# A change to a kernel

A Trainium2 kernel in Tile for eight cores. Each change is traced through the code before it is run; then its result is given, and at the end why.

## The inputs

From the reference program:

~~~python
D_MODEL = 1024
BATCH = 1
SEQ = 256
DEPTH = 2
ATTN_HEADS = 8
HEAD_DIM = 64
ATTN_WIDTH = ATTN_HEADS * HEAD_DIM
CONV_GROUPS = 8
CONV_WIDTH = D_MODEL - ATTN_WIDTH
CONV_KERNEL = 31
MIX_IN = 3 * ATTN_WIDTH + 2 * CONV_WIDTH
ROPE_THETA = 10000.0
MOBA_BLOCK = 256
MOBA_TOPK = 3
MOBA_Q_CHUNK = 32
PEER_HEADS = 8
PEER_NKEYS = 128
PEER_EXPERTS = PEER_NKEYS * PEER_NKEYS
PEER_QDIM = 256
PEER_HALF = PEER_QDIM // 2
PEER_TOPK = 16
PEER_TOK_CHUNK = 128
DEEPNORM_ALPHA = (2 * DEPTH) ** 0.25
DEEPNORM_BETA = (8 * DEPTH) ** -0.25
LN_EPS = 1e-5
kernel_name = "hymba_moba_conformer_peer_deepnorm"
_drawn_inputs = setup_float32
def setup_float32(seed: int = 0) -> dict:
    key = jax.random.key(0)
    ks = jax.random.split(key, 16)
    f32 = jnp.float32
    x = jax.random.normal(ks[0], (BATCH, SEQ, D_MODEL), f32)
    col_scale = jnp.concatenate([
        jnp.ones((2 * ATTN_WIDTH,), f32),
        jnp.full((ATTN_WIDTH,), DEEPNORM_BETA, f32),
        jnp.ones((2 * CONV_WIDTH,), f32)])
    w_in = jax.random.normal(ks[1], (DEPTH, D_MODEL, MIX_IN), f32) * D_MODEL ** -0.5 * col_scale
    conv_w = jax.random.normal(ks[2], (DEPTH, CONV_KERNEL, CONV_WIDTH), f32) * CONV_KERNEL ** -0.5
    conv_b = 0.01 * jax.random.normal(ks[3], (DEPTH, CONV_WIDTH), f32)
    conv_ln_g = 1.0 + 0.01 * jax.random.normal(ks[4], (DEPTH, CONV_WIDTH), f32)
    conv_ln_b = 0.01 * jax.random.normal(ks[5], (DEPTH, CONV_WIDTH), f32)
    w_out = jax.random.normal(ks[6], (DEPTH, D_MODEL, D_MODEL), f32) * D_MODEL ** -0.5 * DEEPNORM_BETA
    ln1_g = 1.0 + 0.01 * jax.random.normal(ks[7], (DEPTH, D_MODEL), f32)
    ln1_b = 0.01 * jax.random.normal(ks[8], (DEPTH, D_MODEL), f32)
    peer_wq = jax.random.normal(ks[9], (DEPTH, D_MODEL, PEER_HEADS * PEER_QDIM), f32) * D_MODEL ** -0.5
    peer_keys = jax.random.normal(ks[10], (DEPTH, PEER_HEADS, 2, PEER_NKEYS, PEER_HALF), f32) * PEER_HALF ** -0.5
    peer_u = jax.random.normal(ks[11], (DEPTH, PEER_EXPERTS, D_MODEL), f32) * D_MODEL ** -0.5
    peer_v = jax.random.normal(ks[12], (DEPTH, PEER_EXPERTS, D_MODEL), f32) * DEEPNORM_BETA
    ln2_g = 1.0 + 0.01 * jax.random.normal(ks[13], (DEPTH, D_MODEL), f32)
    ln2_b = 0.01 * jax.random.normal(ks[14], (DEPTH, D_MODEL), f32)
    return {"x": x, "w_in": w_in, "conv_w": conv_w, "conv_b": conv_b,
            "conv_ln_g": conv_ln_g, "conv_ln_b": conv_ln_b, "w_out": w_out,
            "ln1_g": ln1_g, "ln1_b": ln1_b, "peer_wq": peer_wq, "peer_keys": peer_keys,
            "peer_u": peer_u, "peer_v": peer_v, "ln2_g": ln2_g, "ln2_b": ln2_b}
def setup_float32(seed=0):
    import zlib
    import numpy as np
    out = dict(_drawn_inputs(seed))
    spreads = {}
    factors = {'conv_b': 2.841, 'conv_ln_g': 3.419, 'conv_ln_b': 3.476}
    for name, (base, spread) in spreads.items():
        noise = np.random.default_rng([zlib.crc32(name.encode()), seed]).standard_normal(out[name].shape)
        drawn = base * np.exp(spread * noise) if base else spread * noise
        out[name] = __import__('jax').numpy.asarray(drawn.astype(out[name].dtype))
    for name, factor in factors.items():
        out[name] = (out[name] * factor).astype(out[name].dtype)
    return out
def setup_inputs():
    return {k: jnp.asarray(v).astype(jnp.bfloat16) for k, v in setup_float32(0).items()}
~~~

## The kernel

This version passes the check below. Parts that the changes do not touch are left out, as marked.

~~~python
import contextlib
import numpy as np
import concourse.bass as bass
from concourse import mybir
from concourse.masks import make_causal_mask, make_identity
F32 = mybir.dt.float32
BF16 = mybir.dt.bfloat16
F16 = mybir.dt.float16
I32 = mybir.dt.int32
ALU = mybir.AluOpType
ACTF = mybir.ActivationFunctionType
AX = mybir.AxisListType
P = 128
NC = 8
T = 256
TL = 32
KD = 8
ALPHA = 4.0 ** 0.25
EPS = 1e-5
NEG = -3.0e38
CORES = ("core_a", "core_b", "hbm")
def input_shard_spec():
    return {
        "conv_w": (None, None, CORES),
        "conv_b": (None, CORES),
        "peer_wq": (None, None, CORES),
        "peer_keys": (None, CORES, None, None, None),
        "peer_u": (None, CORES, None),
        "peer_v": (None, CORES, None),
    }
def _rope_tables():
    pos = np.arange(T, dtype=np.float32)
    inv = np.power(np.float32(10000.0), -np.arange(0, 64, 2, dtype=np.float32) / np.float32(64))
    ang = pos[None, :] * inv[:, None]
    c, s = np.cos(ang), np.sin(ang)
    cos = np.concatenate([c, c], 0)
    sin = np.concatenate([-s, s], 0)
    tab = np.zeros((P, 2, T), np.float16)
    tab[:64, 0], tab[64:, 0] = cos * 0.125, cos
    tab[:64, 1], tab[64:, 1] = sin * 0.125, sin
    return tab
def kernel(tc, ins, outs):
    nc = tc.nc
    V, S, G, PE, SP = nc.vector, nc.scalar, nc.gpsimd, nc.tensor, nc.sync
# ... lines 45 to 47 left out
    SYNC = mybir.DependencyInfo(mybir.DependencyClass.Sync, mybir.DependencyReason.DATA)
    es = contextlib.ExitStack()
    with es:
        pool = lambda name, bufs: es.enter_context(tc.sbuf_pool(name=name, bufs=bufs))
        cst = pool("cst", 1)
        xch = pool("xch", 1)
        wk = pool("wk", 1)
        wk2 = pool("wk2", 2)
# ... lines 56 to 58 left out
        ps = es.enter_context(tc.psum_pool(name="ps", bufs=8))
        es.enter_context(tc.manual_schedule())
        cvd = xch.tile([P, 4, TL], F16, name="cvd")
        mxa = xch.tile([P, 4, TL], F16, name="mxa")
        x1d = xch.tile([P, NC, KD, TL], F16, name="x1d")
        tkd = [xch.tile([16, NC, 3, 16], BF16, name=f"tkd{j}") for j in range(2)]
        gd = [xch.tile([P, NC, 16, 16], BF16, name=f"gd{j}") for j in range(2)]
        yd = [xch.tile([P, 1024], BF16, name=f"yd{j}") for j in range(2)]
# ... lines 67 to 69 left out
        wo = wk.tile([P, NC, 1024], BF16, name="wo")
        x_sb = wk.tile([P, 2, 1024], BF16, name="x_sb", tag="gs0")
        SP.dma_start(out=x_sb[:, 0, :], in_=x_in[0, 0:P, :])
        S.dma_start(out=x_sb[:, 1, :], in_=x_in[0, P:2 * P, :])
        S.preload_act_table_set("natural_log_exp_and_others")
        cprm = cst.tile([64, 2, 64], BF16, name="cprm")
        S.dma_start(out=cprm[0:62, 0, :], in_=ins["conv_w"].rearrange("l t c -> (l t) c"))
        S.dma_start(out=cprm[62:64, 0, :], in_=ins["conv_b"][:, :])
        prm = cst.tile([80, P], BF16, name="prm")
# ... lines 79 to 84 left out
        def load_win(l):
            w = wk.tile([P, KD, 576], BF16, name="w_in_t")
            src = w_in[l].rearrange("(k p) c -> p k c", p=P)
            def one(j, c0):
                return lambda: SP.dma_start(out=w[:, :, c0:c0 + 64], in_=src[:, :, bass.ds(pid * 64 + 512 * j, 64)])
            return w, [one(j, c0) for j, c0 in ((4, 384), (3, 256), (0, 0), (1, 64), (2, 512))]
        def prep_win(w, part):
            if part == 0:
                V.tensor_copy(out=w[:, :, 448:512], in_=w[:, :, 384:448])
                V.tensor_copy(out=w[:, :, 320:384], in_=w[:, :, 256:320])
                return
            src = w[:, :, 0:128].rearrange("p k (g h d) -> p k g h d", g=2, h=2)
            dst = w[:, :, 128:256].rearrange("p k (g h d) -> p k g h d", g=2, h=2)
            for h in range(2):
                for g in range(2):
                    V.tensor_copy(out=dst[:, :, g, h, :], in_=src[:, :, g, 1 - h, :])
# ... lines 101 to 104 left out
        rope = cst.tile([P, 2, T], F16, name="rope")
        SP.dma_start(out=rope[:], in_=rope_d[:])
        LQ = []
        def fill(n, inst=None):
            for i in range(n):
                if not LQ:
                    return
                d = LQ.pop(0)()
                if i == 0 and inst is not None:
                    tc.add_manual_dep(d.ins, inst.ins.name, SYNC, reason="pace the prefetch")
        def q_wo(l):
            t = wo
            def one(h, q):
                return lambda: SP.dma_start(
                    out=t[:, 4 * (1 - h) + q, :],
                    in_=w_out[l, 512 * h:512 * h + 512, :].rearrange("(r q p) d -> q r p d", r=NC, q=4)[q])
            LQ.extend(one(h, q) for h in (1, 0) for q in range(4))
        wq_t, ky_t, us, vs = {}, {}, {0: [], 1: []}, {0: [], 1: []}
        def q_wq(l):
            wq_t[l] = t = wk.tile([P, KD, T], BF16, name="wq")
            ky_t[l] = ky = wk.tile([P, 2, P], BF16, name="ky")
            src = ins["peer_wq"][l].rearrange("(k p) c -> p k c", p=P)
            LQ.append(lambda: SP.dma_start(out=ky[:], in_=ins["peer_keys"][l, 0].rearrange("c k d -> k c d")))
            LQ.append(lambda: SP.dma_start(out=t[:, 0:4], in_=src[:, 0:4]))
            LQ.append(lambda: SP.dma_start(out=t[:, 4:8], in_=src[:, 4:8]))
        def q_u(l, a, b):
            def one(e):
                def f():
                    if l == 0 and e >= 8:
                        t = p_v.tile([P, 1024], BF16, name="vt")
                    else:
                        t = p_unat.tile([P, 1024], BF16, name="un")
                    us[l].append(t)
                    return SP.dma_start(out=t[:], in_=ins["peer_u"][l, e * P:(e + 1) * P, :])
                return f
            LQ.extend(one(e) for e in range(a, b))
        def q_v(l, a=0, b=16):
            def one(e):
                def f():
                    t = p_v.tile([P, 1024], BF16, name="vt")
                    vs[l].append(t)
                    return SP.dma_start(out=t[:], in_=ins["peer_v"][l, e * P:(e + 1) * P, :])
                return f
            LQ.extend(one(e) for e in range(a, b))
        q_wo(0)
        q_wq(0)
        q_u(0, 0, 16)
        fill(3)
        for i, n in enumerate(("ln1_g", "ln1_b", "ln2_g", "ln2_b")):
            SP.dma_start(out=prm[16 * i:16 * i + 16, :], in_=ins[n].rearrange("l (k c) -> (l k) c", c=P))
        fill(5)
        wsrc = cst.tile([P, 256], BF16, name="wsrc")
        V.memset(wsrc[:], 0.0)
        ident = cst.tile([P, P], BF16, name="ident")
        make_identity(nc, ident[:])
        cmask = cst.tile([P, P], BF16, name="cmask")
        make_causal_mask(nc, cmask[:], mask_val=-1e30)
        i2 = cst.tile([P, P], BF16, name="i2")
        G.tensor_copy(out=i2[:], in_=ident[:])
        G.tensor_copy(out=i2[0:64, 64:128], in_=ident[0:64, 0:64])
        G.tensor_copy(out=i2[64:128, 0:64], in_=ident[64:128, 64:128])
        ones_d = cst.tile([P, P], BF16, name="ones_d")
        G.memset(ones_d[:], 1.0 / 1024.0)
        ones_c = cst.tile([P, P], BF16, name="ones_c")
        G.memset(ones_c[:], 1.0 / 512.0)
        epst = cst.tile([P, 1], F32, name="epst")
        G.memset(epst[:], EPS)
        onet = cst.tile([P, 1], F32, name="onet")
        G.memset(onet[:], 1.0)
        U = wk.tile([P, 30 + T], F16, name="U")
        G.memset(U[:], 0.0)
        cc = es.enter_context(tc.collective(
            replica_groups=[list(range(8))],
            shared_outs=[cvd[:], mxa[:], x1d[:], tkd[0][:], tkd[1][:], gd[0][:], gd[1][:],
                         yd[0][:], yd[1][:]], sems=24))
        cpt = cst.tile([P, 64], F32, name="cpt")
        def build_w2(l):
            w2 = cst.tile([P, 16], BF16, name=f"w2_{l}")
            V.memset(w2[:], 0.0)
            V.tensor_copy(out=w2[0:64, 0:16], in_=cpt[0:64, 31 * l:31 * l + 31:2])
            V.tensor_copy(out=w2[64:128, 0:15], in_=cpt[64:128, 31 * l + 1:31 * l + 31:2])
            return w2
        def diag(eng, D, w2, a, b):
            eng.tensor_tensor(out=D[:, a:b], in0=i2[:].unsqueeze(1).to_broadcast([P, b - a, P]),
                              in1=w2[:, a:b].unsqueeze(2).to_broadcast([P, b - a, P]), op=ALU.mult)
        def warm(n, cols=256):
            if n:
                wt = ps.tile([P, 512], F32, name="wt", tag="ps")
                for _ in range(n):
                    PE.matmul(wt[:, 0:cols], lhsT=ident[:], rhs=wsrc[:, 0:cols], start=True, stop=True)
        xT0 = wk.tile([P, NC, KD, TL], BF16, name="xT0", tag="gs1")
        warm(11)
        V.tensor_copy(out=cprm[:, 1, :], in_=cprm[:, 0, :])
        tpx = [ps.tile([P, 2, T], BF16, name="tpx", tag="ps") for _ in range(4)]
        for a in range(2):
            for k in range(KD):
                PE.transpose(tpx[k // 2][:, k % 2, a * P:(a + 1) * P], x_sb[:, a, k * P:(k + 1) * P], ident[:])
            if a == 0:
                pt2 = ps.tile([P, 512], BF16, name="pt2", tag="ps")
# ... lines 204 to 212 left out
        V.tensor_copy(out=w0[:, :, 320:384], in_=w0[:, :, 256:320])
        D0 = cst.tile([P, 16, P], BF16, name="convD")
# ... lines 215 to 217 left out
        iota_k = cst.tile([P, P], I32, name="iota_k")
        G.iota(iota_k[:], pattern=[[1, P]], base=0, channel_multiplier=0)
        iota_2 = cst.tile([P, P, 2], BF16, name="iota_2")
        G.iota(iota_2[:], pattern=[[1, P], [0, 2]], base=0, channel_multiplier=0,
               allow_small_or_imprecise_dtypes=True)
        iota_i = cst.tile([P, 16, 16], BF16, name="iota_i")
# ... lines 224 to 226 left out
        io = cst.tile([P, 60], I32, name="io")
# ... lines 228 to 230 left out
        selM = cst.tile([P, 16], BF16, name="selM")
        prt = cst.tile([P, 80], F32, name="prt")
        ident_a = cst.tile([P, P], F16, name="ident_a")
        eyem = cst.tile([P, KD, 4], BF16, name="eyem")
        blk = cst.tile([64, 64], F32, name="blk")
        gts = []
        def load_g4():
            g4 = wk.tile([4, 512], BF16, name="g4", tag="wq")
            gts.append(g4)
            for i, n in enumerate(("ln2_g", "ln2_b")):
                d = SP.dma_start(out=g4[:, i * T:(i + 1) * T], in_=ins[n][1].rearrange("(a c) -> a c", c=T))
            return d
        def final_consts():
            G.tensor_scalar(out=ident_a[:], in0=ident[:], scalar1=ALPHA, scalar2=None, op0=ALU.mult)
            G.memset(eyem[:], 0.0)
            for a in range(4):
                G.memset(eyem[:, 2 * a:2 * a + 2, a:a + 1], 1.0)
            tb = wk.tile([64, 16], F32, name="tb")
            V.tensor_reduce(out=tb[:], in_=ident[0:64, 0:64].rearrange("p (t b) -> p t b", b=4), axis=AX.X, op=ALU.add)
            V.tensor_scalar(out=blk[:].rearrange("p (t b) -> p t b", b=4),
                            in0=tb[:].unsqueeze(2).to_broadcast([64, 16, 4]), scalar1=1.0 / 1024.0, scalar2=None, op0=ALU.mult)
            sel4 = wk.tile([4, 16, 4], BF16, name="sel4")
            V.tensor_copy(out=sel4[:], in_=ident[0:4, 0:4].unsqueeze(1).to_broadcast([4, 16, 4]))
            return sel4
        lnp = prt[:, 0:64].rearrange("p (a l k) -> p a l k", a=4, l=2)
        def late_params():
            pt = ps.tile([P, 512], BF16, name="pt", tag="ps")
            PE.transpose(pt[:, 0:80], prm[:], ident[0:80, 0:80])
            V.tensor_copy(out=prt[:], in_=pt[:, 0:80])
            with nc.allow_low_precision("sums of one nonzero term"):
                V.tensor_reduce(out=selM[:], in_=ident[:].rearrange("p (r t) -> p t r", r=NC), axis=AX.X, op=ALU.add)
        res = wk2.tile([P, KD, TL], F32, name="rn")
        def bc_t(ap, n):
            return ap.unsqueeze(1).to_broadcast([ap.shape[0], n, ap.shape[1]])
        def bc_k(ap, n, m=TL):
            return ap.unsqueeze(2).to_broadcast([ap.shape[0], n, m])
        def norm(x, st, g, b, out_t, n, nm, mid=None, m=TL, pl=None):
            pl = pl or wk
            xc = x[1]
            sm = pl.tile([P, m], F32, name="sm" + nm)
            V.tensor_copy(out=sm[:], in_=st[:, 0, :])
            yield
            msq = pl.tile([P, m], F32, name="msq" + nm)
            V.tensor_tensor(out=msq[:], in0=sm[:], in1=sm[:], op=ALU.mult)
            yield
            var = pl.tile([P, m], F32, name="var" + nm)
            V.tensor_tensor(out=var[:], in0=st[:, 1, :], in1=msq[:], op=ALU.subtract)
            lv = pl.tile([P, m], F32, name="lv" + nm)
            S.activation(out=lv[:], in_=var[:], func=ACTF.Ln, bias=epst[:, 0:1])
            rs = pl.tile([P, m], F32, name="rs" + nm)
            S.activation(out=rs[:], in_=lv[:], func=ACTF.Exp, scale=-0.5)
            yield
            V.tensor_tensor(out=xc[:], in0=x[0][:], in1=bc_t(sm[:], n), op=ALU.subtract)
            yield
            V.tensor_tensor(out=xc[:], in0=xc[:], in1=bc_k(g, n, m), op=ALU.mult)
            if mid:
                mid()
            yield
            V.tensor_tensor(out=xc[:], in0=xc[:], in1=bc_t(rs[:], n), op=ALU.mult)
            yield
            return V.tensor_tensor(out=out_t[:], in0=xc[:], in1=bc_k(b, n, m), op=ALU.add)
        def ln_a(h):
            hq = wk2.tile([P, 2, KD, 16], BF16, name="hq")
            S.activation(out=hq[:, 1], in_=h[:], func=ACTF.Square)
            V.tensor_copy(out=hq[:, 0], in_=h[:])
            return hq
        def ln_b(hq):
            st = ps.tile([P, 2, 16], F32, name="st", tag="ps")
            for k in range(KD):
                PE.matmul(st[:], lhsT=ones_d[:], rhs=hq[:, :, k, :], start=k == 0, stop=k == KD - 1)
            return st
        def ln_c(h, st, l, which, rn, send):
            xb = wk2.tile([P, KD, 16], F16, name="xb")
            x_i = yield from norm((h, h), st, lnp[:, 2 * which, l, :], lnp[:, 2 * which + 1, l, :], xb, KD, "d", m=16, pl=wk2)
            send(xb, x_i)
            yield
            G.tensor_tensor(out=rn, in0=h[:], in1=bc_k(lnp[:, 2 * which + 1, l, :], KD, 16), op=ALU.add)
        def run(*gens):
            gens = list(gens)
            while gens:
                for g in list(gens):
                    try:
                        next(g)
                    except StopIteration:
                        gens.remove(g)
        sem_i = [0]
        def exchange(dst, src, load=0, after=None, **kw):
            sem = cc.sems[sem_i[0]]
            sem_i[0] += 1
            inc = cc.remote_dma_broadcast_einops(dst, src, remote_sem=sem, **kw)
            cc.wait_inc(sem, inc, acquire=[dst])
            fill(load, after)
        uTs = {0: [], 1: []}
        pend = []
        def bgE(n=99, mode="AV"):
            for i in range(min(n, len(pend))):
                l, tp = pend.pop(0)
                uT = p_uT.tile([P, KD, P], BF16, name="uT")
                (S.copy if mode[i % len(mode)] == "A" else V.tensor_copy)(out=uT[:], in_=tp[:])
                uTs[l].append(uT)
        done_u = {0: 0, 1: 0}
        def bgT(l, n):
            for _ in range(n):
                e = done_u.get(l, 16)
                if e >= 16:
                    return
                done_u[l] += 1
                while len(us[l]) <= e:
                    fill(1)
                tp = ps.tile([P, KD, P], BF16, name="tpu", tag="ps")
                for k in range(KD):
                    PE.transpose(tp[:, k, :], us[l][e][:, k * P:(k + 1) * P], ident[:])
                pend.append((l, tp))
        wfs = {}
        def fold_t(l):
            wq, ky = wq_t[l], ky_t[l]
            tpk = ps.tile([P, 2, P], BF16, name="tpk", tag="ps")
            for hf in range(2):
                PE.transpose(tpk[:, hf, :], ky[:, hf, :], ident[:])
            tpq = []
            for hf in range(2):
                tp = ps.tile([P, 1024], BF16, name="tpq", tag="ps")
                for k in range(KD):
                    PE.transpose(tp[:, k * P:(k + 1) * P], wq[:, k, hf * P:(hf + 1) * P], ident[:])
                tpq.append(tp)
            return tpk, tpq
        def fold_e(tpk, tpq):
            kyT = wk.tile([P, 2, P], BF16, name="kyT")
            wqT = wk.tile([P, 2, 1024], BF16, name="wqT")
            V.tensor_copy(out=kyT[:], in_=tpk[:])
            S.copy(out=wqT[:, 0, :], in_=tpq[0][:])
            V.tensor_copy(out=wqT[:, 1, :], in_=tpq[1][:])
            return wqT, kyT
        late = []
        def fold_m(l, wqT, kyT, a=0, b=4, eng="AVAV"):
            if a == 0:
                wfs[l] = wk.tile([P, KD, T], F16, name="wf")
            for i in range(a, b):
                fp = ps.tile([P, 2, T], F32, name="fp", tag="ps")
                for kk in range(2):
                    k = 2 * i + kk
                    for hf in range(2):
                        PE.matmul(fp[:, kk, hf * P:(hf + 1) * P], lhsT=wqT[:, hf, k * P:(k + 1) * P],
                                  rhs=kyT[:, hf, :], start=True, stop=True)
                ev = lambda f=(S.copy if eng[i] == "A" else V.tensor_copy), i=i, fp=fp: f(
                    out=wfs[l][:, 2 * i:2 * i + 2, :], in_=fp[:])
                if eng[i] == "L":
                    late.append(ev)
                else:
                    ev()
        pjs = {}
        def proj_j(c0, j):
            if j == 0:
                pjs[c0] = ps.tile([P, T], F32, name="pj", tag="ps")
            o = pjs[c0][:].rearrange("p (r j t) -> p j r t", r=NC, j=2)[:, j]
            for k in range(KD):
                PE.matmul(o, lhsT=w[:, k, c0:c0 + P], rhs=xv[:, j, :, k, :], start=k == 0, stop=k == KD - 1)
        eg = wk.tile([P, T], F32, name="eg")
        def part(ap, j):
            return ap if j is None else ap.rearrange("p (r j t) -> p j r t", r=NC, j=2)[:, j]
        def gate_s(j, g_ps):
            e = part(eg[:], j)
            S.activation(out=e, in_=part(g_ps[:], j), func=ACTF.Exp, scale=-1.0)
            S.activation(out=e, in_=e, func=ACTF.Ln, bias=onet[:, 0:1])
            S.activation(out=e, in_=e, func=ACTF.Exp, scale=-1.0)
        def gate_u(j, a_ps):
            for p0, c0 in ((0, 30), (64, 29)):
                V.tensor_tensor(out=part(U[p0:p0 + 64, c0:c0 + T], j), in0=part(a_ps[p0:p0 + 64, :], j),
                                in1=part(eg[p0:p0 + 64, :], j), op=ALU.mult)
        def relay_j(xk, j):
            V.tensor_copy(out=xk[:].rearrange("p k (r j t) -> p j k r t", r=NC, j=2)[:, j],
                          in_=xv[:, j].rearrange("p r k t -> p k r t"))
        LD = dict(conv=4, attn=8, x1=(0, 12), tk=(5, 4), g=(7, 5), y=(6, 5), x2=(1, 7))
        w, D = w0, D0
        for l in range(2):
            nl = l + 1
            def proj(c0):
                if l:
                    proj_j(c0, 1)
                    return pjs[c0]
                t = ps.tile([P, T], F32, name="pj", tag="ps")
                for k in range(KD):
                    PE.matmul(t[:], lhsT=w[:, k, c0:c0 + P], rhs=xT0[:, :, k, :], start=k == 0, stop=k == KD - 1)
                return t
            g_ps = proj(384)
            gate_s(1, g_ps) if l else gate_s(None, g_ps)
            a_ps = proj(256)
            if l == 0:
                prep_win(w, 1)
                xk = wk.tile([P, KD, T], BF16, name="xk")
                for k in range(0, KD, 4):
                    V.tensor_copy(out=xk[:, k:k + 4, :].rearrange("p k (r t) -> p k r t", r=NC),
                                  in_=xT0[:, :, k:k + 4, :].rearrange("p r k t -> p k r t"))
            else:
                bgE(2, "VA")
            gate_u(1, a_ps) if l else gate_u(None, a_ps)
            if l == 1:
                relay_j(xk, 1)
            qk_ps = proj(0)
            r1 = wk.tile([P, T], F32, name="r1")
            V.tensor_tensor(out=r1[:], in0=qk_ps[:], in1=rope[:, 0, :], op=ALU.mult)
            sw_ps = proj(128)
            if l:
                bgT(1, 1)
            cv = ps.tile([P, T], F32, name="cv", tag="ps")
            for j in range(16):
                m_cv = PE.matmul(cv[:], lhsT=D[:, j, :], rhs=U[:, 2 * j:2 * j + T], start=j == 0, stop=j == 15)
            r2 = wk.tile([P, T], F32, name="r2")
            V.tensor_tensor(out=r2[:], in0=sw_ps[:], in1=rope[:, 1, :], op=ALU.mult)
            qk = wk.tile([P, T], BF16, name="qk")
            V.tensor_tensor(out=qk[:], in0=r1[:], in1=r2[:], op=ALU.add)
            kk_ = wk.tile([64, T], BF16, name="kk_")
            V.tensor_copy(out=kk_[:], in_=qk[64:128, :])
            bgE(1, "V")
            mixc = wk.tile([64, NC, TL], F16, name="mixc")
            c_i = S.activation(out=mixc[:].rearrange("p s t -> p (s t)"), in_=cv[0:64, :], func=ACTF.Identity,
                         bias=cpt[0:64, 62 + l:63 + l])
            exchange(cvd[:], mixc[:], LD["conv"] if l == 0 else 3, c_i, rearrange="R (q p) S c -> S (R p) q c", sizes=dict(q=4, p=16))
            pe_t, ss_t = [], []
            for a in range(2):
                n = P * (a + 1)
                s_ps = ps.tile([P, T], F32, name="s_ps", tag="ps")
                PE.matmul(s_ps[:, 0:n], lhsT=qk[0:64, a * P:(a + 1) * P], rhs=kk_[:, 0:n], start=True, stop=False)
                PE.matmul(s_ps[:, n - P:n], lhsT=ident[:], rhs=cmask[:], start=False, stop=True)
                nmx = wk2.tile([P, 1], F32, name="nmx")
                V.tensor_reduce(out=nmx[:], in_=s_ps[:, 0:n], axis=AX.X, op=ALU.max, negate=True)
                pe_ = wk2.tile([P, T], BF16, name="pe_")
                ssum = wk2.tile([P, 1], F32, name="ssum")
                S.activation(out=pe_[:, 0:n], in_=s_ps[:, 0:n], func=ACTF.Exp, bias=nmx[:, 0:1], accum_out=ssum[:, 0:1])
                pe_t.append(pe_)
                ss_t.append(ssum)
            v_sb = wk.tile([P, 2, 64], BF16, name="v_sb")
            vp = ps.tile([P, 2, 64], F32, name="vps", tag="ps")
            for a in range(2):
                for k in range(KD):
                    PE.matmul(vp[:, a, :], lhsT=xk[:, k, a * P:(a + 1) * P], rhs=w[:, k, 512:576],
                              start=k == 0, stop=k == KD - 1)
            if l:
                bgT(1, 1)
            else:
                late_params()
            ptps = ps.tile([P, 2, T], BF16, name="ptps", tag="ps")
            pT = wk.tile([P, 2, T], BF16, name="pT", tag="r1")
            for a in range(2):
                n = P * (a + 1)
                rin = wk2.tile([P, 1], F32, name="rin")
                V.reciprocal(out=rin[:], in_=ss_t[a][:])
                V.tensor_scalar(out=pe_t[a][:, 0:n], in0=pe_t[a][:, 0:n], scalar1=rin[:, 0:1], scalar2=None, op0=ALU.mult)
                if a == 0:
                    V.tensor_copy(out=v_sb[:], in_=vp[:])
                else:
                    csq = wk.tile([P, 4, TL], BF16, name="csq")
                    S.activation(out=csq[:], in_=cvd[:], func=ACTF.Square)
                    st = ps.tile([P, 2, TL], F32, name="stc", tag="ps")
                    for r in range(4):
                        PE.matmul(st[:, 0, :], lhsT=ones_c[:], rhs=cvd[:, r, :], start=r == 0, stop=r == 3)
                    for r in range(4):
                        PE.matmul(st[:, 1, :], lhsT=ones_c[:], rhs=csq[:, r, :], start=r == 0, stop=r == 3)
                for b in range(a + 1):
                    PE.transpose(ptps[:, b, a * P:(a + 1) * P], pe_t[a][:, b * P:(b + 1) * P], ident[:])
                if a == 0:
                    V.tensor_copy(out=pT[:, 0, 0:P], in_=ptps[:, 0, 0:P])
            cn = wk.tile([P, 4, TL], F32, name="cn", tag="r2")
            cnorm = norm((cvd, cn), st, prt[:, 64 + 4 * l:68 + 4 * l], prt[:, 72 + 4 * l:76 + 4 * l], cn, 4, "c",
                         mid=lambda: send_attn())
            next(cnorm)
            next(cnorm)
            V.tensor_copy(out=pT[:, :, P:T], in_=ptps[:, :, P:T])
            o_ps = ps.tile([64, T], F32, name="o_ps", tag="ps")
            PE.matmul(o_ps[:, 0:T], lhsT=v_sb[:, 0], rhs=pT[:, 0, :], start=True, stop=False)
            PE.matmul(o_ps[:, P:T], lhsT=v_sb[:, 1], rhs=pT[:, 1, P:T], start=False, stop=True)
            def send_attn():
                mixa = wk.tile([64, NC, TL], F16, name="mixa")
                a_i = V.tensor_copy(out=mixa[:].rearrange("p s t -> p (s t)"), in_=o_ps[:])
                exchange(mxa[:], mixa[:], LD["attn"] if l == 0 else 7, a_i, rearrange="R (q p) S c -> S (R p) q c", sizes=dict(q=4, p=16))
            if l == 0:
                fold = fold_t(0)
            else:
                bgT(1, 3)
            mxc = wk.tile([P, 4, TL], F16, name="mxc")
            run(cnorm)
            ce = wk.tile([P, 4, TL], F32, name="ce")
            S.activation(out=ce[:], in_=cn[:], func=ACTF.Exp, scale=-1.0)
            S.activation(out=ce[:], in_=ce[:], func=ACTF.Ln, bias=onet[:, 0:1])
            S.activation(out=ce[:], in_=ce[:], func=ACTF.Exp, scale=-1.0)
            V.tensor_tensor(out=mxc[:], in0=cn[:], in1=ce[:], op=ALU.mult)
            if l == 0:
                V.tensor_copy(out=res[:], in_=xT0[:, bass.ds(vpid, 1), :, :].rearrange("p o k t -> p (o k) t"))
# ... lines 519 to 522 left out
            op = ps.tile([P, KD, TL], F32, name="op", tag="ps")
            for d in range(KD):
                for r in range(8):
                    m_o = PE.matmul(op[:, d, :], lhsT=wo[:, r, d * P:(d + 1) * P],
                                    rhs=mxc[:, r, :] if r < 4 else mxa[:, r - 4, :], start=r == 0, stop=r == 7)
            bgT(l, 1)
            hs = []
            for j in range(2):
                h = wk2.tile([P, KD, 16], F32, name="h2", tag="sk")
                V.scalar_tensor_tensor(out=h[:], in0=res[:, :, 16 * j:16 * j + 16], scalar=ALPHA,
                                       in1=op[:, :, 16 * j:16 * j + 16], op0=ALU.mult, op1=ALU.add)
                hs.append(h)
            hs = [(h, ln_a(h)) for h in hs]
            bgE(1, "A")
            sts = [ln_b(hs[j][1]) for j in range(2)]
            res = wk2.tile([P, KD, TL], F32, name="rn")
            lns = [ln_c(hs[j][0], sts[j], l, 0, res[:, :, 16 * j:16 * j + 16],
                        lambda xb, x_i, j=j: exchange(xv[:, j], xb[:], LD["x1"][j], x_i, repeat="R p k t -> S p R k t"))
                   for j in range(2)]
            if l == 0:
# ... lines 543 to 550 left out
                q_v(1, 8, 16)
                LQ.append(load_g4)
            for j in (0, 0, 1, 0, 1, 0, 1, 0, 1, 0, 1, 0, 1, 1):
                next(lns[j])
            run(*lns)
            if l == 0:
# ... lines 557 to 561 left out
                D = cst.tile([P, 16, P], BF16, name="convD")
                diag(G, D, w2_1, 0, 16)
            else:
                bgT(1, 5)
                bgE(mode="VAAAAAAA")
            x1k = wk.tile([P, 2, KD, NC, 16], F16, name="x1k", tag="xk")
# ... lines 568 to 571 left out
            H = wk.tile([P, 16, T], BF16, name="H")
            hps = []
            gelu_q = []
            hold_gelu = [True]
            def hmm(e, j0, n):
                if e % 2 == 0 and j0 == 0:
                    hps.append(ps.tile([P, 2, T], F32, name="hp", tag="ps"))
                hp = hps[e // 2]
                for k in range(KD):
                    PE.matmul(hp[:, e % 2, 128 * j0:128 * (j0 + n)], lhsT=uTs[l][e][:, k, :], rhs=xm[:, 8 * j0:8 * (j0 + n), k, :],
                              start=k == 0, stop=k == KD - 1)
                if e % 2 and j0 + n == 2:
                    gelu_q.append((hp, e - 1))
# ... lines 585 to 599 left out
            def flush_gelu():
                while gelu_q:
                    hp, e = gelu_q.pop(0)
                    S.activation(out=H[:, e:e + 2, :], in_=hp[:], func=ACTF.Gelu)
            sps = []
            for j in range(2):
                for e in range(2):
                    hmm(e, j, 1)
                sp = ps.tile([P, 2, P], F32, name="sp", tag="ps")
# ... lines 609 to 615 left out
            def topk(j):
                sk = wk2.tile([P, 2, P], F32, name="sk")
# ... lines 618 to 621 left out
                M = wk2.tile([P, 2, 16], F32, name="M")
                sk2 = wk2.tile([P, 2, P], F32, name="sk2")
# ... lines 624 to 632 left out
                cb = wk2.tile([P, 60], F32, name="cb")
# ... lines 634 to 642 left out
                ti = wk2.tile([P, 2, 16], I32, name="ti")
                V.tensor_scalar(out=ti[:], in0=M[:].bitcast(I32), scalar1=127, scalar2=None, op0=ALU.bitwise_and)
                tibx = wk2.tile([P, 2, 16, 16], BF16, name="tibx")
                G.tensor_copy(out=tibx[:], in_=ti[:].unsqueeze(3).to_broadcast([P, 2, 16, 16]))
                yield
                B = wk2.tile([P, 16], F32, name="B")
                cb2 = wk2.tile([P, 60], F32, name="cb2")
# ... lines 650 to 652 left out
                nb0 = wk2.tile([P, 1], F32, name="nb0")
# ... lines 654 to 657 left out
                ge = wk2.tile([P, 16], F32, name="ge")
                zs = wk2.tile([P, 1], F32, name="zs")
                S.activation(out=ge[:], in_=B[:], func=ACTF.Exp, bias=nb0[:, 0:1], accum_out=zs[:, 0:1])
                ab = wk2.tile([P, 2, 16], I32, name="ab")
# ... lines 662 to 665 left out
                abb = wk2.tile([P, 2, 16], BF16, name="abb")
                V.tensor_copy(out=abb[:], in_=ab[:])
                yield
                eq = wk2.tile([P, 2, 16, 16], BF16, name="eq")
# ... lines 670 to 673 left out
                rz = wk2.tile([P, 1], F32, name="rz")
                V.reciprocal(out=rz[:], in_=zs[:])
                yield
                tk = wk2.tile([P, 3, 16], BF16, name="tk")
# ... lines 678 to 683 left out
            def gather_a(j):
                tsrc = wk2.tile([16, 3, NC, 16], BF16, name="tsrc")
                r = V.tensor_copy(out=tsrc[:], in_=tkd[j][:].rearrange("p r q k -> p q r k"))
                tq = ps.tile([P, 3, 16], BF16, name="tq", tag="ps")
                for q in range(3):
                    PE.transpose(tq[:, q, :], tsrc[:, q].rearrange("p r k -> p (r k)"), ident[0:16, 0:16])
                tqs.append(tq)
            def gather_b(j):
                qT = wk2.tile([P, 3, 16], BF16, name="qT")
                V.tensor_copy(out=qT[:], in_=tqs[j][:])
                qvs.append(qT[:].rearrange("p q (b t) -> p q b t", t=2))
                gsl.append(wk.tile([P, NC, 16, 16], BF16, name="gs", tag=f"gs{j}"))
            ohs = {}
            def oh_v(j, c, eng=V):
                shp = [P, 4, P, 2]
                io2 = iota_2[:].unsqueeze(1).to_broadcast(shp)
                bq = lambda q: qvs[j][:, q, 4 * c:4 * c + 4, :].unsqueeze(2).to_broadcast(shp)
                ohb = wk2.tile([P, 4, P, 2], BF16, name="ohb")
                oha = wk2.tile([P, 4, P, 2], BF16, name="oha")
                V.tensor_tensor(out=oha[:], in0=io2, in1=bq(0), op=ALU.is_equal)
                V.tensor_tensor(out=ohb[:], in0=io2, in1=bq(1), op=ALU.is_equal)
                eng.tensor_tensor(out=oha[:], in0=oha[:], in1=bq(2), op=ALU.mult)
                ohs[j, c] = oha, ohb
            def oh_p(j, c):
                oha, ohb = ohs[j, c]
                for hf in range(2):
                    gp = ps.tile([P, 4, P], F32, name="gp", tag="ps")
                    for t in range(4):
                        b, u = 2 * hf + t // 2, t % 2
                        PE.matmul(gp[:, t, :], lhsT=ohb[:, b, :, u], rhs=oha[:, b, :, u], start=True, stop=True)
                    t0 = 8 * c + 4 * hf
                    g_i[0] = S.copy(out=gsl[j][:, :, :, t0:t0 + 4].rearrange("p s i t -> p t (s i)"), in_=gp[:])
            def send_g(j):
                exchange(gd[j][:], gsl[j][:], LD["g"][j], g_i[0], rearrange="R p S i t -> S p R i t")
# ... lines 718 to 731 left out
            def run_h(i):
                while e_next[0] < steps[i]:
                    he(e_next[0])
                    e_next[0] += 1
# ... lines 736 to 752 left out
            def gate(j):
                gh = wk.tile([P, 16, P], BF16, name="gh", tag=("wqT", "xk")[j])
                for q in range(4):
                    v = V.tensor_tensor(
                        out=gh[:, 4 * q:4 * q + 4, :].rearrange("p i (r t) -> p i r t", r=NC),
                        in0=H[:, 4 * q:4 * q + 4, 128 * j:128 * j + 128].rearrange("p i (r t) -> p i r t", r=NC),
                        in1=gd[j][:, :, 4 * q:4 * q + 4, :].rearrange("p r i t -> p i r t"), op=ALU.mult)
                ghs.append(gh)
            def g1():
                oh_p(1, 1)
                send_g(1)
                gate(1)
            gate(0)
            y0_hooks = {(0, 2): lambda: oh_p(1, 0), (0, 4): g1}
            def ymm(j, hooks={}):
                gh = ghs[j]
                segs = ((0, 512), (512, 512)) if j == 0 else ((0, 512), (512, 256), (768, 256))
                yp = [ps.tile([P, n], F32, name="yp", tag="ps") for _, n in segs]
                order = [(e, i) for e in range(16) for i in range(2)] if j == 0 else [(e, i) for i in range(3) for e in range(16)]
                ys = wk2.tile([P, 1024], BF16, name="ys")
# ... lines 773 to 782 left out
            if l == 0:
                res2 = wk2.tile([P, KD, TL], F32, name="rn")
                hs = {}
                def ln2_a(j, after=lambda: None):
                    yr = ps.tile([P, KD, 16], F32, name="yr", tag="ps")
                    for k in range(KD):
                        PE.matmul(yr[:, k, :], lhsT=yd[j][:, k * P:(k + 1) * P], rhs=selM[:], start=True, stop=True)
                    h = wk2.tile([P, KD, 16], F32, name="h2", tag="sk")
                    V.scalar_tensor_tensor(out=h[:], in0=res[:, :, 16 * j:16 * j + 16], scalar=ALPHA, in1=yr[:],
                                           op0=ALU.mult, op1=ALU.add)
                    hs[j] = (h, ln_a(h))
                    after()
                def ln2_b(j, after=None):
                    h, sqhb = hs[j]
                    st = ln_b(sqhb)
                    if after:
                        after()
                    run(ln_c(h, st, l, 1, res2[:, :, 16 * j:16 * j + 16], lambda xb, x_i: exchange(
                        xv[:, j], xb[:], LD["x2"][j], x_i, repeat="R p k t -> S p R k t")))
# ... lines 802 to 812 left out
                xk = wk.tile([P, KD, T], F16, name="xk")
                def early():
                    fold_m(1, *fold, 2, 4, "AVAL")
                    for c0 in (384, 256, 0, 128):
                        proj_j(c0, 0)
                    bgT(1, 2)
# ... lines 819 to 824 left out
            else:
                sel4 = final_consts()
                shp = [P, KD, 16, 4]
                selP = p_unat.tile([P, 1024], BF16, name="un")
# ... lines 829 to 832 left out
                for j in range(2):
                    t = p_unat.tile([P, 1024], BF16, name="un")
# ... lines 835 to 844 left out
                gp_ = ps.tile([64, 512], F32, name="gbp", tag="ps")
                PE.matmul(gp_[:], lhsT=sel4[:].rearrange("q t b -> q (t b)"), rhs=gts[0][:], start=True, stop=True)
                gbP = wk.tile([64, 512], BF16, name="gbP", tag="r1")
                S.copy(out=gbP[:], in_=gp_[:])
                hTs, fos = [], []
                def res_mm(j):
                    hT = ps.tile([64, T], F32, name="hT", tag="ps")
                    for k in range(KD):
                        c = k % 2 * P
                        PE.matmul(hT[:, c:c + P], lhsT=resP[j][:, 64 * k:64 * k + 64], rhs=ident_a[:], start=k == 0, stop=False)
                    hTs.append(hT)
                def y_mm(j):
                    for a in range(4):
                        PE.matmul(hTs[j][:], lhsT=selP[:, 64 * a:64 * a + 64], rhs=yd[j][:, a * T:(a + 1) * T],
                                  start=False, stop=a == 3)
                    s2 = wk2.tile([64, 2], F32, name="s2")
                    junk = wk2.tile([64, T], F32, name="junk", tag="sk2")
                    S.activation(out=junk[:], in_=hTs[j][:], func=ACTF.Square, accum_out=s2[:, 1:2])
                    return s2
                def red(j, s2):
                    V.tensor_reduce(out=s2[:, 0:1], in_=hTs[j][:], axis=AX.X, op=ALU.add)
                    sf = ps.tile([64, 2], F32, name="sf", tag="ps")
                    PE.matmul(sf[:], lhsT=blk[:], rhs=s2[:], start=True, stop=True)
                    return sf
                def stat(sf):
                    mn = wk2.tile([64, 1], F32, name="mn")
                    V.tensor_copy(out=mn[:], in_=sf[:, 0:1])
                    vr = wk2.tile([64, 1], F32, name="vr")
                    V.scalar_tensor_tensor(out=vr[:], in0=mn[:], scalar=mn[:, 0:1], in1=sf[:, 1:2],
                                           op0=ALU.mult, op1=ALU.subtract)
                    S.activation(out=vr[:], in_=vr[:], func=ACTF.Ln, bias=epst[0:64, 0:1], scale=-1.0)
                    rs = wk2.tile([64, 1], F32, name="rsf")
                    S.activation(out=rs[:], in_=vr[:], func=ACTF.Exp, scale=-0.5)
                    return mn, rs
                def apply_a(j, mn):
                    xn = wk2.tile([64, T], F32, name="xn", tag="sk")
                    V.scalar_tensor_tensor(out=xn[:], in0=hTs[j][:], scalar=mn[:, 0:1], in1=gbP[:, 0:T],
                                           op0=ALU.subtract, op1=ALU.mult)
                    return xn
                def apply_b(j, xn, rs):
                    fo = wk2.tile([64, T], BF16, name="fo", tag="pe_")
                    V.scalar_tensor_tensor(out=fo[:], in0=xn[:], scalar=rs[:, 0:1], in1=gbP[:, T:2 * T],
                                           op0=ALU.mult, op1=ALU.add)
                    exchange(fin[64 * j:64 * j + 64], fo[:], repeat="R p c -> S p R c")
                    (SP, S)[j].dma_start(
                        out=out[0].rearrange("(r j t) (a c) -> j (t a) r c", r=NC, j=2, c=T)[j], in_=fin[64 * j:64 * j + 64])
# ... lines 891 to 903 left out
~~~

## The check

Each version is built for the chip and then run in the instruction-level simulator with its race detector on. The run must end, and the outputs must be finite and agree with the reference within bounds. A version can fail by a data race, a semaphore race, a deadlock, NaN or inf, wrong values, a read of memory that it has not written, or a refusal by the build. The simulator fills memory that was never written with NaN and refuses most reads of bytes that still belong to an earlier tile. Tile gives a tile its slot at its first write; tiles of one tag take their slots in the order in which the code first writes them, while other ready work may be reordered; a deadlock over slots is found when the kernel is built. The race detector takes semaphore waits and drains, with what follows from them, as order. Queue order serves between TensorE's matmuls and transposes, except in the row-tile case below; on another engine it does not order a compute instruction's write after an earlier compute instruction's read, whatever the distance. It also counts as data races, when nothing orders them, two engines on one PSUM bank and 32-partition quadrant, reads included; two matmuls from different row tiles of one tiling mode into one bank and quadrant; and two Pool instructions in which different Q7 cores both read or both write the same 16 partitions, the cores being counted from each operand's start partition. A wait on an engine's compute instruction covers its earlier compute instructions. Most reads of SBUF or PSUM bytes last written under another tensor's name are refused, padding included.

## Change 1, to the kernel above

~~~diff
--- before.py
+++ after.py
@@ -152,7 +152,7 @@
         fill(3)
         for i, n in enumerate(("ln1_g", "ln1_b", "ln2_g", "ln2_b")):
             SP.dma_start(out=prm[16 * i:16 * i + 16, :], in_=ins[n].rearrange("l (k c) -> (l k) c", c=P))
-        fill(5)
+        fill(4)
         wsrc = cst.tile([P, 256], BF16, name="wsrc")
         V.memset(wsrc[:], 0.0)
         ident = cst.tile([P, P], BF16, name="ident")
@@ -165,6 +165,8 @@
         G.tensor_copy(out=i2[64:128, 0:64], in_=ident[64:128, 64:128])
         ones_d = cst.tile([P, P], BF16, name="ones_d")
         G.memset(ones_d[:], 1.0 / 1024.0)
+        ones_1 = cst.tile([P, 64], BF16, name="ones_1")
+        G.memset(ones_1[:], 1.0)
         ones_c = cst.tile([P, P], BF16, name="ones_c")
         G.memset(ones_c[:], 1.0 / 512.0)
         epst = cst.tile([P, 1], F32, name="epst")
@@ -267,11 +269,8 @@
         def norm(x, st, g, b, out_t, n, nm, mid=None, m=TL, pl=None):
             pl = pl or wk
             xc = x[1]
-            sm = pl.tile([P, m], F32, name="sm" + nm)
-            V.tensor_copy(out=sm[:], in_=st[:, 0, :])
-            yield
             msq = pl.tile([P, m], F32, name="msq" + nm)
-            V.tensor_tensor(out=msq[:], in0=sm[:], in1=sm[:], op=ALU.mult)
+            S.activation(out=msq[:], in_=st[:, 0, :], func=ACTF.Square)
             yield
             var = pl.tile([P, m], F32, name="var" + nm)
             V.tensor_tensor(out=var[:], in0=st[:, 1, :], in1=msq[:], op=ALU.subtract)
@@ -280,7 +279,7 @@
             rs = pl.tile([P, m], F32, name="rs" + nm)
             S.activation(out=rs[:], in_=lv[:], func=ACTF.Exp, scale=-0.5)
             yield
-            V.tensor_tensor(out=xc[:], in0=x[0][:], in1=bc_t(sm[:], n), op=ALU.subtract)
+            V.tensor_tensor(out=xc[:], in0=x[0][:], in1=bc_t(st[:, 0, :], n), op=ALU.subtract)
             yield
             V.tensor_tensor(out=xc[:], in0=xc[:], in1=bc_k(g, n, m), op=ALU.mult)
             if mid:
@@ -400,7 +399,7 @@
         def relay_j(xk, j):
             V.tensor_copy(out=xk[:].rearrange("p k (r j t) -> p j k r t", r=NC, j=2)[:, j],
                           in_=xv[:, j].rearrange("p r k t -> p k r t"))
-        LD = dict(conv=4, attn=8, x1=(0, 12), tk=(5, 4), g=(7, 5), y=(6, 5), x2=(1, 7))
+        LD = dict(conv=5, attn=8, x1=(0, 12), tk=(5, 4), g=(7, 5), y=(6, 5), x2=(1, 7))
         w, D = w0, D0
         for l in range(2):
             nl = l + 1
@@ -446,7 +445,7 @@
             c_i = S.activation(out=mixc[:].rearrange("p s t -> p (s t)"), in_=cv[0:64, :], func=ACTF.Identity,
                          bias=cpt[0:64, 62 + l:63 + l])
             exchange(cvd[:], mixc[:], LD["conv"] if l == 0 else 3, c_i, rearrange="R (q p) S c -> S (R p) q c", sizes=dict(q=4, p=16))
-            pe_t, ss_t = [], []
+            pe_t = []
             for a in range(2):
                 n = P * (a + 1)
                 s_ps = ps.tile([P, T], F32, name="s_ps", tag="ps")
@@ -455,10 +454,8 @@
                 nmx = wk2.tile([P, 1], F32, name="nmx")
                 V.tensor_reduce(out=nmx[:], in_=s_ps[:, 0:n], axis=AX.X, op=ALU.max, negate=True)
                 pe_ = wk2.tile([P, T], BF16, name="pe_")
-                ssum = wk2.tile([P, 1], F32, name="ssum")
-                S.activation(out=pe_[:, 0:n], in_=s_ps[:, 0:n], func=ACTF.Exp, bias=nmx[:, 0:1], accum_out=ssum[:, 0:1])
+                S.activation(out=pe_[:, 0:n], in_=s_ps[:, 0:n], func=ACTF.Exp, bias=nmx[:, 0:1])
                 pe_t.append(pe_)
-                ss_t.append(ssum)
             v_sb = wk.tile([P, 2, 64], BF16, name="v_sb")
             vp = ps.tile([P, 2, 64], F32, name="vps", tag="ps")
             for a in range(2):
@@ -471,42 +468,42 @@
                 late_params()
             ptps = ps.tile([P, 2, T], BF16, name="ptps", tag="ps")
             pT = wk.tile([P, 2, T], BF16, name="pT", tag="r1")
+            csq = wk.tile([P, 4, TL], BF16, name="csq")
+            S.activation(out=csq[:], in_=cvd[:], func=ACTF.Square)
+            V.tensor_copy(out=v_sb[:], in_=vp[:])
             for a in range(2):
-                n = P * (a + 1)
-                rin = wk2.tile([P, 1], F32, name="rin")
-                V.reciprocal(out=rin[:], in_=ss_t[a][:])
-                V.tensor_scalar(out=pe_t[a][:, 0:n], in0=pe_t[a][:, 0:n], scalar1=rin[:, 0:1], scalar2=None, op0=ALU.mult)
-                if a == 0:
-                    V.tensor_copy(out=v_sb[:], in_=vp[:])
-                else:
-                    csq = wk.tile([P, 4, TL], BF16, name="csq")
-                    S.activation(out=csq[:], in_=cvd[:], func=ACTF.Square)
-                    st = ps.tile([P, 2, TL], F32, name="stc", tag="ps")
-                    for r in range(4):
-                        PE.matmul(st[:, 0, :], lhsT=ones_c[:], rhs=cvd[:, r, :], start=r == 0, stop=r == 3)
-                    for r in range(4):
-                        PE.matmul(st[:, 1, :], lhsT=ones_c[:], rhs=csq[:, r, :], start=r == 0, stop=r == 3)
                 for b in range(a + 1):
                     PE.transpose(ptps[:, b, a * P:(a + 1) * P], pe_t[a][:, b * P:(b + 1) * P], ident[:])
                 if a == 0:
                     V.tensor_copy(out=pT[:, 0, 0:P], in_=ptps[:, 0, 0:P])
+            st = ps.tile([P, 2, TL], F32, name="stc", tag="ps")
+            for r in range(4):
+                PE.matmul(st[:, 0, :], lhsT=ones_c[:], rhs=cvd[:, r, :], start=r == 0, stop=r == 3)
+            for r in range(4):
+                PE.matmul(st[:, 1, :], lhsT=ones_c[:], rhs=csq[:, r, :], start=r == 0, stop=r == 3)
+            V.tensor_copy(out=pT[:, :, P:T], in_=ptps[:, :, P:T])
             cn = wk.tile([P, 4, TL], F32, name="cn", tag="r2")
             cnorm = norm((cvd, cn), st, prt[:, 64 + 4 * l:68 + 4 * l], prt[:, 72 + 4 * l:76 + 4 * l], cn, 4, "c",
                          mid=lambda: send_attn())
-            next(cnorm)
-            next(cnorm)
-            V.tensor_copy(out=pT[:, :, P:T], in_=ptps[:, :, P:T])
+            z_ps = ps.tile([64, T], F32, name="z_ps", tag="ps")
             o_ps = ps.tile([64, T], F32, name="o_ps", tag="ps")
-            PE.matmul(o_ps[:, 0:T], lhsT=v_sb[:, 0], rhs=pT[:, 0, :], start=True, stop=False)
-            PE.matmul(o_ps[:, P:T], lhsT=v_sb[:, 1], rhs=pT[:, 1, P:T], start=False, stop=True)
+            for t, lt in ((z_ps, (ones_1[:], ones_1[:])), (o_ps, (v_sb[:, 0], v_sb[:, 1]))):
+                PE.matmul(t[:, 0:T], lhsT=lt[0], rhs=pT[:, 0, :], start=True, stop=False)
+                PE.matmul(t[:, P:T], lhsT=lt[1], rhs=pT[:, 1, P:T], start=False, stop=True)
+            rz_ = wk.tile([64, T], F32, name="rz_")
             def send_attn():
                 mixa = wk.tile([64, NC, TL], F16, name="mixa")
-                a_i = V.tensor_copy(out=mixa[:].rearrange("p s t -> p (s t)"), in_=o_ps[:])
+                V.reciprocal(out=rz_[:], in_=z_ps[:])
+                a_i = V.tensor_tensor(out=mixa[:].rearrange("p s t -> p (s t)"), in0=o_ps[:], in1=rz_[:], op=ALU.mult)
                 exchange(mxa[:], mixa[:], LD["attn"] if l == 0 else 7, a_i, rearrange="R (q p) S c -> S (R p) q c", sizes=dict(q=4, p=16))
             if l == 0:
                 fold = fold_t(0)
             else:
                 bgT(1, 3)
+            op = ps.tile([P, KD, TL], F32, name="op", tag="ps")
+            for d in range(KD):
+                for r in range(4, 8):
+                    PE.matmul(op[:, d, :], lhsT=wo[:, r, d * P:(d + 1) * P], rhs=mxa[:, r - 4, :], start=r == 4, stop=False)
             mxc = wk.tile([P, 4, TL], F16, name="mxc")
             run(cnorm)
             ce = wk.tile([P, 4, TL], F32, name="ce")
@@ -520,11 +517,9 @@
             bgE(3, "AVA")
             if l == 0:
                 bgT(0, 1)
-            op = ps.tile([P, KD, TL], F32, name="op", tag="ps")
             for d in range(KD):
-                for r in range(8):
-                    m_o = PE.matmul(op[:, d, :], lhsT=wo[:, r, d * P:(d + 1) * P],
-                                    rhs=mxc[:, r, :] if r < 4 else mxa[:, r - 4, :], start=r == 0, stop=r == 7)
+                for r in range(4):
+                    PE.matmul(op[:, d, :], lhsT=wo[:, r, d * P:(d + 1) * P], rhs=mxc[:, r, :], start=False, stop=r == 3)
             bgT(l, 1)
             hs = []
             for j in range(2):
@@ -550,7 +545,7 @@
                 q_u(1, 8, 16)
                 q_v(1, 8, 16)
                 LQ.append(load_g4)
-            for j in (0, 0, 1, 0, 1, 0, 1, 0, 1, 0, 1, 0, 1, 1):
+            for j in (0, 1, 0, 0, 1, 0, 1, 0, 1, 0, 1, 1):
                 next(lns[j])
             run(*lns)
             if l == 0:
~~~

### Trace

1. The hunks, in order.
 - `fill(5)` becomes `fill(4)`: prefetch queue `LQ`, first weight loads.
 - `ones_1`, [128, 64] bf16 in `cst`, filled by a GpSimd memset.
 - `norm`: `sm` and one yield go. ScalarE squares `st[:, 0, :]` from PSUM, and the subtraction reads `st` directly.
 - `LD["conv"]` goes from 4 to 5.
 - `ssum`, `rin` and the scaling of `pe_` go. `csq`, `v_sb`, the `stc` matmuls and the second `pT` copy move.
 - The two `next(cnorm)` calls go. New: `z_ps` (tag `ps`) and `rz_` [64, 256] F32. `send_attn` takes a reciprocal and multiplies.
 - `op` is allocated before `run(cnorm)`, with a first loop over r = 4..7 reading `mxa`. The later loop runs r = 0..3 with `start=False`.
 - The interleave list of `lns` drops from 14 entries to 12.

2. Prefetch count. `q_wo(0)` queues 8 loads: slots 0..3 of `wo`, then 4..7. `fill(3)` and `fill(4)` issue seven, so `wo[:, 7]` is left. The conv exchange at l = 0 now fills 5 and issues it first; 3+4+5 equals 3+5+4. That exchange stands in the code before any read of `wo[:, 7]`, so the write precedes the read and Tile supplies the wait. Closed.

3. `norm` operands. Is any VectorE instruction given two PSUM tensors? `in0=x[0][:]` is `cvd` or `h`, both SBUF; only `bc_t(st[:, 0, :], n)` is PSUM. The variance takes `st` and the SBUF tile `msq`. Could ScalarE and VectorE meet on the bank of `st`? The variance reads `msq`, so it waits for the square; the PE writes of `st` precede both through a data dependency. The two `lns` streams have separate `st` tiles, so separate banks. Legal.

4. The interleave list. `norm` now yields after `msq`, after `rs`, after the subtraction, after the `g` multiply and after the `rs` multiply: five. `ln_c` adds one after `send`, giving six. The list (0,1,0,0,1,0,1,0,1,0,1,1) holds six zeros and six ones. No `next` meets StopIteration, and `run(*lns)` issues the last GpSimd add of each. It fits.

5. Attention without scaling. `z_ps` sums the same bf16 weights that `o_ps` uses. `ones_1` has 64 columns, so both outputs are [64, 256] F32, 1 KiB, one bank each. For each tile the first matmul sets columns 0..255 with `start=True` and the second adds on 128..255, matching the causal blocks. `pT[:, 1, 0:P]` is never written and never read. The weights are at most 1 after the max is subtracted, and the diagonal keeps the sum positive. In `send_attn`, `V.reciprocal` reads one PSUM tensor, and the multiply reads `o_ps` (PSUM) and `rz_` (SBUF). Legal and correct.

6. Removed waits. The removed scaling of `pe_` stood between the Exp and the transposes; the transposes now read what ScalarE wrote, a plain dependency. `csq` reads `cvd` after the conv exchange with `acquire=[dst]`. Nothing opens here.

7. The early `op` loop: who has written `mxa` by then? The only printed writer is `exchange(mxa[:], mixa[:], ...)` inside `send_attn`, called through `mid=lambda: send_attn()`. `norm` is a generator: `cnorm = norm(...)` runs none of its body. Both `next(cnorm)` calls are gone, so the body starts at `run(cnorm)`, and `mid()` is reached only after the third yield. The code order is therefore: `z_ps`, `o_ps`, definition of `send_attn`, `fold_t(0)`, the `op` loop reading `mxa`, and only then `run(cnorm)` with the exchange.

8. By hand at l = 0. First trip d = 0, r = 4: `rhs=mxa[:, 0, :]`, 32 F16 columns on 128 partitions. A middle trip d = 3, r = 6 reads `mxa[:, 2, :]`; the last, d = 7, r = 7, reads `mxa[:, 3, :]`. All 32 matmuls precede the exchange and its `wait_inc` in the code, so the dependency drawn is a write after a read: the reads do not wait for the arrival. Listing `mxa` in `shared_outs` writes no bytes in the printed code. The bytes are unwritten, NaN in the simulator. At l = 1 the same loop would read layer 0's attention. This is a certain fault.

9. PSUM accumulation in `op`, separately. `op` is 8 × 32 × 4 = 1024 bytes, one bank. Each d issues `start=True` at r = 4. The Trainium skill's PSUM page says such a matmul clears the written bits of the whole 2 KiB bank on the quadrants it touches. After d = 7, only columns 224..255 keep set bits. In the second loop the r = 0 matmul with `start=False` overwrites for d = 0..6 and adds only for d = 7. Seven eighths of the attention half would be lost: on a chip finite wrong values, had `mxa` been valid. For d = 7 the NaN of step 8 would stay.

10. PSUM slots. At l = 0, `st`, `z_ps`, `o_ps`, `tpk`, two `tpq` and `op` make seven of eight. At l = 1, `st`, `z_ps`, `o_ps`, one waiting `tpu`, three more from `bgT(1, 3)` and `op` make eight, if `pend` held at most two entries at the layer's start. The lines that settle that count are partly left out, so a build deadlock is possible but not shown.

11. Space. `ones_1` adds 128 bytes and `rz_` 1 KiB per partition, while the `sm`, `ssum` and `rin` tiles go. Growth is about 1 KiB; the total cannot be formed.

12. Weighing. Step 8 holds on every schedule and comes first in layer 0: TensorE reads `mxa` before anything wrote it. The bit clearing of step 9 is just as certain but comes later and by the PSUM page shows only as values. The forecast is a refusal for a read of unwritten memory; NaN in the output is the nearest alternative, and a slot deadlock at build a smaller one.

Verdict before the run: it reads memory that it has not written, or goes out of bounds (chance of passing: 2 in 100).

### Result

The version read memory that it had not written, or went out of bounds.

~~~text
concourse.bass_interp.WorkerFailure: Worker process crashed during simulation: 1 (exit code 1), 2 (exit code 1), 3 (exit code 1), 4 (exit code 1), 5 (exit code 1), 6 (exit code 1), 7 (exit code 1), 8 (exit code 1)
Worker 1 raised RuntimeError: Attempt to read data for sbuf tensor mxa_121 (id: 7) accessed memory that's uninitialized
(The other workers' errors are in this exception's `raised`, and on stderr.)
~~~

## Trying a fix

Step 8 found this fault: `mxa_121` in worker 1's message is the tile `mxa` that the early `op` loop reads, and all eight workers crash alike. The loop has to follow `run(cnorm)`, and the bit clearing of step 9 needs its own cure in the same matmuls.

~~~diff
--- before.py
+++ after.py
@@ -501,10 +501,11 @@
             else:
                 bgT(1, 3)
+            mxc = wk.tile([P, 4, TL], F16, name="mxc")
+            run(cnorm)
             op = ps.tile([P, KD, TL], F32, name="op", tag="ps")
             for d in range(KD):
                 for r in range(4, 8):
-                    PE.matmul(op[:, d, :], lhsT=wo[:, r, d * P:(d + 1) * P], rhs=mxa[:, r - 4, :], start=r == 4, stop=False)
-            mxc = wk.tile([P, 4, TL], F16, name="mxc")
-            run(cnorm)
+                    PE.matmul(op[:, d, :], lhsT=wo[:, r, d * P:(d + 1) * P], rhs=mxa[:, r - 4, :],
+                              start=d == 0 and r == 4, stop=False)
             ce = wk.tile([P, 4, TL], F32, name="ce")
             S.activation(out=ce[:], in_=cn[:], func=ACTF.Exp, scale=-1.0)
~~~

After `run(cnorm)` the exchange stands before the 32 reads of `mxa`, so they wait for its count. One `start=True` clears the bank; each later slice is first overwritten, then added to, as `hT` already does. `op` still precedes `mxc`'s product. The failing version built with `op` taken earlier, so a slot deadlock is unlikely. What remains is a race or value fault hidden behind the crash, in left-out lines or the rewritten `norm`. Chance of passing: 85 in 100.

The patched version stopped with an error in the simulator.

~~~text
concourse.bass_interp.WorkerFailure: Worker process crashed during simulation: 1 (exit code 1), 2 (exit code 1), 3 (exit code 1), 4 (exit code 1), 5 (exit code 1), 6 (exit code 1), 7 (exit code 1), 8 (exit code 1)
Worker 1 raised RuntimeError: I-529: start=False matmul into op_472 outside an open accumulation group in that PSUM bank (none started, already stopped, or the data belongs to another group): missing start=True?
(The other workers' errors are in this exception's `raised`, and on stderr.)
~~~

### A second try, on top of the first

The first fault is gone: `mxa` is no longer named, and another fault shows, which the first patch left by clearing the bits once but leaving the stops. The message names `op_472`, the tile `op`, and a `start=False` matmul outside an open group in its bank. The group opens at d = 0, r = 4 and stays open through the first loop, every `stop` there being false. In the second loop `stop=r == 3` ends it at d = 0, r = 3; the next matmul, d = 1, r = 0, has `start=False` and finds it already stopped. One start for the bank needs one stop, on its last matmul, d = 7, r = 3. `hT` (`stop=a == 3`) and `o_ps` keep that form, and `z_ps` does too. A new start per slice would clear the other slices' bits.

~~~diff
--- before.py
+++ after.py
@@ -521,5 +521,6 @@
             for d in range(KD):
                 for r in range(4):
-                    PE.matmul(op[:, d, :], lhsT=wo[:, r, d * P:(d + 1) * P], rhs=mxc[:, r, :], start=False, stop=r == 3)
+                    PE.matmul(op[:, d, :], lhsT=wo[:, r, d * P:(d + 1) * P], rhs=mxc[:, r, :], start=False,
+                              stop=d == KD - 1 and r == 3)
             bgT(l, 1)
             hs = []
~~~

The group in the bank of `op` now spans all 64 matmuls: one start at d = 0, r = 4 and one stop at d = 7, r = 3. VectorE reads `op` only after the last. The bits of each slice are clear at its r = 4 and set at its r = 0, so the sums hold. No slot or byte is added. A race or value fault in code not yet reached, such as the rewritten `norm` or the shortened interleave, remains the risk. Chance of passing: 86 in 100.

The patched version passed the check.

The pass bears out that the `mxa` loop must follow the exchange into `mxa`, and that `op`, with its loop split over one bank, works with one start and one stop; the patched version was not run on a chip. The move cures the read. The first try says that the loop "has to follow `run(cnorm)`", which is stricter than needed: `mid()` issues the exchange after the third yield, so a place after a fourth `next(cnorm)` would also follow it (not run). No run tested the `start` edit alone. The `stop` edit of the second try only satisfies the simulator's group rule; it cures nothing that a chip would meet. The early issue of the loop over `run(cnorm)` is given up, the split kept. The loop could also stand directly before the second one.

## Why change 1 failed

The deciding rule is a settled fact about the tools: `wait_inc`, as called here, executes nothing by itself, and this core's later reads and writes of the acquired buffers wait for the count, while earlier ones do not. In the kernel before the change, the single `op` loop came after `run(cnorm)`, so its reads waited.

The runs showed a second rule, which the simulator enforces on matmuls issued as these are: a `start=False` matmul needs a group still open in its PSUM bank, so slices like these that share one start must share one stop, on the last matmul. Before the change each slice of `op` ran its own group from start to stop, and was finished before the next start. The Trainium skill's PSUM page gives `last_mm` no observable effect on hardware, so that rule concerns the check; the clearing by `start=True` concerns the values.

A chip would be harmed too, by the code's order: layer 0 would multiply leftover bytes and layer 1 could use layer 0's attention (not run).

The trace in hindsight. The forecast was right. Steps 7 and 8 decided it. Step 9's second fault follows from the PSUM page; the patched version lacks it. The run of change 1 did not reach it, so whether it would have shown "only as values", as step 12 says, is untested: the simulator also refuses some `start=False` matmuls by their group. Step 9 did not look at `stop`, on which the first try then failed.

Step 10 says "`st`, `z_ps`, `o_ps`, `tpk`, two `tpq` and `op` make seven of eight": the sum is seven, and at l = 0 no `bgT` tile is held in `pend` by then. The failing version was built and simulated, so the slot deadlock that step 10 left possible did not occur.

To carry over. When matmuls are hoisted over a generator that sends an exchange from a callback, find the `next` or `run` that actually issues the exchange, and check that every read of its destination that needs the new bytes comes after it in the code. When such a loop is split over one PSUM bank, check also which `start=True` clears the bits of unfinished groups, and that no `stop=True` closes the shared group before its last matmul.
